# A change to a kernel

A Trainium2 kernel in raw Bass. Each change is traced through the code before it is run; then its result is given, and at the end why.

## The inputs

From the reference program:

~~~python
D_MODEL = 2048
BATCH = 1
SEQ = 256
DEPTH = 1
HEAD_DIM = 128
SB_HEADS = 8
DSA_HEADS = 8
IDX_HEADS = 16
IDX_DIM = 64
TOPK_MAX = 256
D_FF = 5632
CONV_WIDTH = 3
Q_BLOCK = 128
ROPE_THETA = 10000.0
NORM_EPS = 1e-6
N_MOD = 6
SB_WIDTH = SB_HEADS * HEAD_DIM
DSA_WIDTH = DSA_HEADS * HEAD_DIM
IDX_Q_WIDTH = IDX_HEADS * IDX_DIM
IN_SPLIT_SIZES = (SB_WIDTH, SB_WIDTH, SB_WIDTH, DSA_WIDTH, DSA_WIDTH, DSA_WIDTH,
                  IDX_Q_WIDTH, IDX_DIM, IDX_HEADS, D_MODEL, D_MODEL)
IN_WIDTH = 3 * SB_WIDTH + 3 * DSA_WIDTH + IDX_Q_WIDTH + IDX_DIM + IDX_HEADS + 2 * D_MODEL
N_META = 16
CONV_W = D_MODEL // 2
N_CONV_GROUPS = 16
CONV_K = 3
RWKV_W = D_MODEL // 2
HEAD_N = 64
N_RWKV_HEADS = RWKV_W // HEAD_N
DECAY_LORA = 96
AAA_LORA = 96
GATE_LORA = 256
FFN_K = 3
RMS_EPS = 1e-6
GN_EPS = 64e-5
DECAY_SCALE = math.exp(-0.5)
CONV_COLS = 3 * CONV_W
RWKV_COLS = 3 * RWKV_W + DECAY_LORA + AAA_LORA + GATE_LORA
IN_COLS = CONV_COLS + RWKV_COLS
def setup_inputs(seed=0):
    out = dict(first_inputs(seed))
    for name, value in second_inputs(seed + 1).items():
        if name != "x":
            out[name + "_2"] = value
    return out
def setup_inputs(seed=0):
    import zlib
    import numpy as np
    out = dict(_drawn_inputs(seed))
    spreads = {}
    factors = {'conv_b': 4.674,
     'w_decay_up_2': 8.0,
     'a_up_2': 3.4,
     'k_k_2': 8.0,
     'ln_x_w_2': 2.995,
     'ln_x_b_2': 7.735}
    for name, (base, spread) in spreads.items():
        noise = np.random.default_rng([zlib.crc32(name.encode()), seed]).standard_normal(out[name].shape)
        drawn = base * np.exp(spread * noise) if base else spread * noise
        out[name] = jnp.asarray(drawn.astype(out[name].dtype))
    for name, factor in factors.items():
        out[name] = (out[name] * factor).astype(out[name].dtype)
    return out
~~~

## The kernel

This version passes the check below. Parts that the changes do not touch are left out, as marked.

~~~python
import math
from contextlib import ExitStack
import numpy as np
import concourse.bass as bass
from concourse import mybir
F32 = mybir.dt.float32
F32R = mybir.dt.float32r
I32 = mybir.dt.int32
ACT = mybir.ActivationFunctionType
ALU = mybir.AluOpType
AX = mybir.AxisListType.X
P = 128
D = 2048
WORK = 18432
KD = D // P
T = 256
META = 16
NT = META + T
# ... lines 19 to 26 left out
SLOT = KH * UNIT
NSLOT = 4
LATE = 512
# ... lines 30 to 54 left out
KW = W // P
# ... lines 56 to 86 left out
    if phase in CROSSED and first(i) and u < 4:
# ... lines 88 to 90 left out
    return 2 if phase in CROSSED and first(i) and s == 0 else 2 * s + 1
# ... lines 92 to 98 left out
    count, before = [0] * NSLOT, {}
    for name, iters, units, slots, dmas in STREAM:
        before[name] = list(count)
# ... lines 102 to 105 left out
    count, before = 0, {}
    for name, iters, units, _, _ in STREAM:
        before[name] = count
# ... lines 109 to 152 left out
def build(nc, A, out):
    before, unit0 = landed_before(), units_before()
    with ExitStack() as ctx:
# ... lines 156 to 164 left out
        bank = ctx.enter_context(nc.psum_tensor("bank", [P, 8, 512], F32))
        ring = sb("ring", [P, NSLOT, SLOT])
        whi_at = cursor[0]
        whi = sb("whi", [P, 2, SLOT], F32R)
        wlo = sb("wlo", [P, 2, SLOT], F32R)
        res = sb("res", [P, KD, NT])
        hx_at = cursor[0]
        hx = sb("hx", [P, KD, 2, NT], F32R)
        hhi, hlo = hx[:, :, 0, :], hx[:, :, 1, :]
        hT = sb("hraw", [P, KD, 2, NT], at=hx_at)[:, :, 1, :]
# ... lines 175 to 182 left out
        consts = sb("consts", [P, cwidth])
# ... lines 184 to 191 left out
        rms = sb("rms", [P, NT], at=xs_at + 4 * 4 * NT)
        cums = sb("cums", [P, KW, NT], at=xs_at)
        squares = sb("squares", [P, KW, NT], at=xs_at)
        late_ring = sb("late_ring", [P, NSLOT, LATE], at=xs_at)
# ... lines 196 to 206 left out
        work = sb("work", [P, WORK])
# ... lines 208 to 216 left out
        def const(name):
            lo, hi = cw[name]
            return consts[:, lo:hi]
        def carve(*shapes, of=None):
            at, views, whole = 0, [], work if of is None else of
# ... lines 222 to 236 left out
        def weights(slot, k, n):
            return ring[:, slot, 0:k * n].rearrange("p (k n) -> p k n", k=k)
        def parts(u, k, n):
            return tuple(w[:, u % 2, 0:k * n].rearrange("p (k n) -> p k n", k=k) for w in (whi, wlo))
        params_in, consts_in = sem("params_in"), sem("consts_in")
        x_loaded = sem("x_loaded")
        landed = [sem(f"landed{s}") for s in range(NSLOT)]
        hi_done, lo_done, used = sem("hi_done"), sem("lo_done"), sem("used")
        x_hi, x_lo = sem("x_hi"), sem("x_lo")
        tile_done = sem("tile_done")
        h_scaled, h_hi, h_lo, h_meta = sem("h_scaled"), sem("h_hi"), sem("h_lo"), sem("h_meta")
        y_hi, y_lo = sem("y_hi"), sem("y_lo")
        ada_used = sem("ada_used")
        late_landed = [sem(f"late_landed{n}") for n in range(NSLOT)]
# ... lines 251 to 253 left out
        rms_ready, gated, gates_spilled, gates_landed = (
            sem(n) for n in ("rms_ready", "gated", "gates_spilled", "gates_landed"))
# ... lines 256 to 259 left out
        squared, summed, rooted = (sem(n) for n in ("squared", "summed", "rooted"))
# ... lines 261 to 272 left out
        c_landed, c_ready = sem("c_landed"), sem("c_ready")
# ... lines 274 to 297 left out
        def multiplied(eng, phase, u, i):
            eng.wait_ge(used, twice(phase, u, i) + 2)
        def twice(phase, u, i):
            return i * (2 * PLAN[phase][2]) + 2 * (unit0[phase] + u)
        def half_of(t, u, h, n):
            return t[:, u % 2, h * SLOT // 2:(h * SLOT + n) // 2]
        def round_half(phase, u, i, h, n=SLOT):
            if h == 0:
                arrived(nc.scalar, phase, u, i)
# ... lines 307 to 320 stand in the diff
        def is_split(pe, phase, u, h, i):
            pe.wait_ge(lo_done, twice(phase, u, i) + (h + 1))
        KI_N = KH * 144
        def first_half_read(eng, phase):
            eng.wait_ge(used, twice(phase, PLAN[phase][2] - 1, PLAN[phase][1] - 1) + 1)
        def all_read(eng, phase):
            multiplied(eng, phase, PLAN[phase][2] - 1, PLAN[phase][1] - 1)
        def ahead(split, phase, i, last):
# ... lines 329 to 341 left out
        def round_x(phase, u, i, srcs):
            if isinstance(i, int) and i == 0 and u < 2:
                pass
            else:
                nc.scalar.wait_ge(used, twice(phase, u, i) - 2)
# ... lines 347 to 352 left out
        def rest_x(phase, u, i, srcs):
            nc.vector.wait_ge(x_hi, x_number(phase, u, i) + 1)
            at = 0
            for src in srcs:
                n = src.shape[-1]
                last = nc.vector.tensor_tensor(xlo[:, u % 2, at:at + n], src, xhi[:, u % 2, at:at + n].bitcast(F32), ALU.subtract)
                at += n
            last.then_inc(x_lo, 1)
        def threefold(out_ap, a, b, start, stop):
            kw = dict(skip_group_check=True)
            nc.tensor.matmul(out_ap, a[0], b[0], start=start, stop=False, **kw)
            nc.tensor.matmul(out_ap, a[0], b[1], start=False, stop=False, **kw)
            return nc.tensor.matmul(out_ap, a[1], b[0], start=False, stop=stop, **kw)
        def twofold(b, a, x, start, stop):
            kw = dict(skip_group_check=True)
# ... lines 368 to 378 left out
        mergedT = work[:, 4 * KW * T:6 * KW * T].rearrange("p (k t) -> p k t", k=KD)
        angles = lowT[:, 4:8, :]
        turns = lowT[:, 8:12, :]
        qiT = lowT[:, 4:12, :]
        kiT = lowT[:, 12, :]
        relu = lowT[:, 13:16, :].rearrange("p a t -> p (a t)")
        posf = lowT[:, 12, :]
        posi = lowT[:, 13, :].bitcast(I32)
        small = small[:, 0, :]
        c_all = work[:, 6 * KW * T - 5 * LATE:6 * KW * T - 5 * LATE + D]
        c_chunk = [work[:, WORK - 2 * LATE:WORK - LATE], work[:, WORK - LATE:WORK]]
        c_late = c_chunk + [consts[:, cw["past"][0]:cw["past"][0] + LATE], work[:, WORK - 3 * LATE:WORK - 2 * LATE]]
        yb_at = KW * T
        gate_a = work[:, 0:KD * T].rearrange("p (a t) -> p a t", a=KD)
        def ada_tile(u):
            return work[:, u % ADA_SLOTS * D:(u % ADA_SLOTS + 1) * D]
        wo_ring = work[:, 0:NSLOT * LATE].rearrange("p (a n) -> p a n", a=NSLOT)
        past, seen = const("past"), const("seen")
        assert UP_END <= WORK - 3 * LATE
        gates_at = 2 * 8 * T + KD * T + 2 * KD * T
        gates = work[:, gates_at:gates_at + 2 * T].rearrange("p (a t) -> p a t", a=2)
        assert gates_at + 4 * T <= WORK - 2 * LATE
        ropeA, ropeB = work[:, gates_at:gates_at + 2 * T], work[:, gates_at + 2 * T:gates_at + 4 * T]
        QI_BANK = [1, 2, 0, 1]
# ... lines 403 to 416 left out
        tiles = work[:, 0:7 * KW * NT].rearrange("p (k t) -> p k t", k=7 * KW)
# ... lines 418 to 425 left out
        raM, bM, kM, vM = carve((8, 2, C), (8, C), (8, C), (8, C), of=ring[:, 0:2, :].rearrange("p a n -> p (a n)"))
        NMs = (NM0, NM1)
        NL_meta, TT_meta, G_meta = carve((8, P), (8, C), (8, C), of=ring[:, 2, :])
        NM_meta, = carve((8, C), of=ring[:, 3, :])
# ... lines 430 to 439 left out
        spare_const = consts[:, cw["past"][0]:cw["seen"][1]]
# ... lines 441 to 470 left out
        gate_store = nc.dram_tensor("gate_store", (P, KD, T), F32).ap()
        block = ctx.enter_context(nc.Block())
        def phase_end(eng, n, meet=True, stands_for=1):
            eng.drain().then_inc(phase_done, stands_for)
            if meet:
                eng.wait_ge(phase_done, 3 * n)
        @block.sync
        def _(sp):
# ... lines 479 to 506 stand in the diff
                    return lo_done, twice(name, u, i) + 2
                def body(i):
                    for u in range(per):
                        if first(i) and u < slots:
                            if free[u] is not None:
                                sp.wait_ge(*free[u])
                        else:
                            sp.wait_ge(*read(u - slots, i))
                        for dst, src in units(u, i):
                            sp.dma_start(dst, src).then_inc(landed[u % slots], 16)
                repeat(sp, count, body)
                for s in range(slots):
                    free[s] = read(per - slots + s, count - 1)
# ... lines 520 to 537 left out
            phase("sb", halves_of("sb", A["w_in"], lambda s: SB_OFF + s * W, UNIT))
            wv = feature_major(A["w_in"])
# ... lines 540 to 545 left out
            phase("qi", halves_of("qi", A["w_in"], lambda s: QI_OFF + s * UNIT, 0))
            phase("dsa", halves_of("dsa", A["w_in"], lambda s: DSA_OFF + s * W, UNIT))
            def merge_units(u, i):
                if u >= 2:
                    return half_unit(A["w_oab"], u, u, i * UNIT)
                return half_unit(A["w_in"], u, u, i * UNIT + (GATE_OFF + D))
            phase("merge", merge_units)
            phase("wo", row_units(A["w_oab"]))
            def up_units(name, w):
                return halves_of(name, w, lambda s: (s % 2) * F + (s // 2) * UNIT, 2 * UNIT)
            phase("up", up_units("up", A["w_up"]))
            phase("down", row_units(A["w_down"]))
            w2 = A["w_in_2"]
# ... lines 559 to 565 left out
            sp.wait_ge(*free[3])
            sp.dma_start(ring[0:LORA, 3, 0:W], A["w_decay_up_2"]).then_inc(lora_landed, 16)
            sp.dma_start(ring[0:LORA, 3, W:2 * W], A["a_up_2"]).then_inc(lora_landed, 16)
            phase("conv2", halves_of("conv2", w2, lambda s: s * W, UNIT))
            sp.wait_ge(loraup_tiles, 2 * KW)
            sp.wait_ge(w1_done, 1)
            sp.dma_start(weights(3, 2, W), feature_major(A["g_up_2"])).then_inc(lora_landed, 16)
            free[3] = (gate_tiles, KW)
            free[0] = free[1] = (tok_done, 4)
            free[2] = (y_done, 1)
            def mix_units(u, i):
                v = feature_major(A["w_out_2"])[:, 2 * u:2 * u + 2, :]
                return [(weights(u % NSLOT, 2, W), v[:, :, i * W:(i + 1) * W])]
            phase("mix2", mix_units)
            phase("up2", up_units("up2", A["w_gate_up_2"]))
            phase("down2", row_units(A["w_down_2"]))
            multiplied(sp, "up2", PLAN["up2"][2] - 1, PLAN["up2"][1] - 1)
            sp.dma_start(g_rows[:], A["g_rows"]).then_inc(params_in, 16)
            for b in range(8):
                t, q = b // 4, b % 4
                sp.wait_ge(tile_done, TOLD["result"] + b + 1)
                sp.dma_start(out[:, t, q * 512:(q + 1) * 512], weighed[:, b, :]).then_inc(stored, 16)
            sp.wait_ge(stored, 8 * 16)
        norms = {"act": 0, "pe": 0, "dve": 0}
        squares_made = {"act": 0, "pe": 0}
        def take_turned(quarter, b, copy):
            t, f = quarter // 2, 4 * (quarter % 2 * 2 + b)
            return copy(x1[:, f:f + 4, t * P:(t + 1) * P], bank[:, 6 + b, :].rearrange("p (k d) -> p k d", k=4))
        def row_made(eng, b):
            if b in (5, 7):
                eng.wait_ge(used, twice("down2", PLAN["down2"][2] - 1, PLAN["down2"][1] - 1) + (b - 3) // 2)
            else:
                eng.wait_ge(f_done, 6 * (KF - 1) + (1, 2, 3, 4, 5, None, 6)[b])
        def square_tiles(n, ks, src, ready=None):
            for k in ks:
                if ready:
                    ready(k)
                squares_made["act"] += 1
                nc.scalar.activation(sq[:, k, 0:n], src(k), ACT.Square).then_inc(squared, 1)
        def load_root_table():
            n = norms["act"]
            nc.scalar.activation(root_table[:, n:n + 1], epsc[:, 0:1], ACT.Sqrt)
        def norm_root(act, n):
            norms["act"] += 1
            act.wait_ge(summed, norms["act"])
            nc.scalar.activation(rms[:, 0:n], bank[:, 0, 0:n], ACT.Sqrt, scale=1.0 / D, bias=epsc[:, 0:1]).then_inc(rooted, 1)
        def norm_pe(pe, n, free=None, free_squares=1, added=False):
            if free:
                pe.wait_ge(*free)
# ... lines 615 to 624 left out
        def root_of_groups(act, n, norm):
            width, _ = token_groups(n)
            norms["act"] += 1
            act.wait_ge(summed, 2 * norm)
            nc.scalar.activation(rms[:, 0:width], bank[:, 0, 0:width], ACT.Sqrt, scale=1.0 / D, bias=epsc[:, 0:1]).then_inc(rooted, 1)
        def sums_by_group(pe, n, free, free_squares=1, added=False):
            width, starts = token_groups(n)
            pe.wait_ge(*free)
# ... lines 633 to 635 left out
            for k in ks:
                pe.wait_ge(squared, made + max(KD // 2 + 1 if added else free_squares, k + 1))
                for g, at in enumerate(starts):
                    last = nc.tensor.matmul(bank[32 * g:32 * g + 32, 0, 0:width], ones[:, 0:32], sq[:, k, at:at + width],
                                            start=k == 0, stop=k == KD - 1, skip_group_check=True)
            last.then_inc(summed, 1)
        def spread_groups(pe, n, norm):
            width, starts = token_groups(n)
            pe.wait_ge(rms_ready, norm + 1)
            for g, at in enumerate(starts):
                last = nc.tensor.matmul(bank[:, 7, at:at + width], const("ident")[:, 32 * g:32 * g + 1].to_broadcast([P, P]), rms[:, 0:width],
                                        start=True, stop=True, skip_group_check=True)
            last.then_inc(summed, 1)
        def inverse_of_groups(dve, n):
            width, _ = token_groups(n)
            norms["dve"] += 1
            dve.wait_ge(rooted, norms["dve"])
            nc.vector.reciprocal(rms[:, 0:width], rms[:, 0:width]).then_inc(rms_ready, 1)
        handed = {"act": 0, "dve": 0}
        def hand_act(n, shift=None, before_last=None, beside={}):
            m = handed["act"]
            handed["act"] += 1
            for k in range(KD):
# ... lines 659 to 663 left out
                if shift is None:
                    ins = nc.scalar.activation(hhi[:, k, 0:n], hT[:, k, 0:n], ACT.Copy)
                else:
                    ins = nc.scalar.activation(hhi[:, k, 0:n], hT[:, k, 0:n], ACT.Identity, bias=shift[:, k:k + 1])
                ins.then_inc(h_hi, 1)
        def hand_scaled(src, g, n, k):
            nc.vector.scalar_tensor_tensor(hT[:, k, 0:n], src[:, k, :], g[:, k:k + 1], bank[:, 7, 0:n], ALU.mult, ALU.mult)\
                .then_inc(h_scaled, 1)
        def hand_rest(n, shift, k):
            nc.vector.wait_ge(h_hi, KD * handed["dve"] + k + 1)
            nc.vector.scalar_tensor_tensor(hlo[:, k, 0:n], hT[:, k, 0:n], shift[:, k:k + 1],
                                           hhi[:, k, 0:n].bitcast(F32), ALU.add, ALU.subtract).then_inc(h_lo, 1)
        x1 = res[:, :, META:NT]
        h1 = (hhi[:, :, 0:T], hlo[:, :, 0:T])
        hx1 = hx[:, :, :, 0:T]
        @block.tensor
        def _(pe):
            pe.wait_ge(ones_set, 1)
            norm_pe(pe, T)
            handed_on = [0]
            def keep_warm(b, count):
                for _ in range(count):
                    nc.tensor.matmul(bank[:, b, 0:T], ones[:], consts[:, 0:T], start=True, stop=True)
            def tile_handed(k):
                pe.wait_ge(h_lo, KD * (handed_on[0] - 1) + k + 1)
            def hand_over(quarter):
# ... lines 690 to 703 stand in the diff
            def halves(quarter, k=KH):
                return range(quarter % 2 * (k // 2), (quarter % 2 + 1) * (k // 2))
            def project(phase, n, i, token_major, dst, between=None):
                for quarter in range(4):
                    half = quarter // 2
                    if first(i) and n == 0 and quarter == 0 and phase == "sb":
                        pe.wait_ge(gated, 1)
                    is_split(pe, phase, 2 * n + half, quarter % 2, i)
                    w = parts(half, KH, UNIT)
                    for t in range(2):
                        tt = slice(t * P, (t + 1) * P)
                        for k in halves(quarter):
                            kk_ = half * KH + k
                            to, start, stop = bank[:, dst, t * T:(t + 1) * T], kk_ == 0 and t == 0, half == 1 and k == KH - 1
                            if token_major:
                                a, b = [x[:, kk_, tt] for x in h1], [x[:, k, :] for x in w]
                            else:
                                a, b = [x[:, k, tt] for x in w], [x[:, kk_, :] for x in h1]
                            last = threefold(to, a, b, start, stop)
                    last.then_inc(used, 1)
# ... lines 724 to 765 left out
            for quarter in range(4):
                half = quarter // 2
                is_split(pe, "ki", half, quarter % 2, 0)
                w = [half_of(x, half, quarter % 2, KI_N).rearrange("p (k n) -> p k n", k=KH // 2) for x in (whi, wlo)]
                tiles_in = [(k, quarter * (KH // 2) + k) for k in range(KH // 2)]
                for k, kk_ in tiles_in:
                    threefold(bank[:, 0, 0:T], [x[:, k, 0:P] for x in w], [x[:, kk_, :] for x in h1], kk_ == 0, kk_ == KD - 1)
                for k, kk_ in tiles_in:
                    last = threefold(bank[0:IDX_HEADS, 0, T:2 * T], [x[:, k, P:144] for x in w], [x[:, kk_, :] for x in h1],
                                     False, kk_ == KD - 1)
                last.then_inc(used, 1)
# ... lines 777 to 790 left out
            for s in range(4):
                pe.wait_ge(*qi_free[s])
                for quarter in range(4):
                    half = quarter // 2
                    is_split(pe, "qi", 2 * s + half, quarter % 2, 0)
                    w = parts(half, KH, UNIT)
                    for t in range(2):
                        for k in halves(quarter):
                            kk_ = half * KH + k
                            last = threefold(bank[:, QI_BANK[s], t * T:(t + 1) * T], [x[:, k, t * P:(t + 1) * P] for x in w],
                                             [x[:, kk_, :] for x in h1], kk_ == 0 and t == 0, kk_ == KD - 1)
                    last.then_inc(used, 1)
# ... lines 803 to 852 left out
            def merge(i):
# ... lines 854 to 857 left out
                for quarter in range(4):
                    half = quarter // 2
                    is_split(pe, "merge", half, quarter % 2, i)
                    w = parts(half, KH, UNIT)
                    for t in range(2):
                        for k in halves(quarter):
                            kk_ = half * KH + k
                            last = threefold(bank[:, GATE_B, t * T:(t + 1) * T], [x[:, k, t * P:(t + 1) * P] for x in w],
                                             [x[:, kk_, :] for x in h1], kk_ == 0 and t == 0, kk_ == KD - 1)
                    last.then_inc(used, 1)
# ... lines 868 to 871 left out
                for s, b in enumerate((OUT_A, OUT_B)):
# ... lines 873 to 875 left out
                    for h in range(2):
# ... lines 877 to 884 left out
                        last.then_inc(used, 1)
            repeat(pe, 8, merge)
            phase_end(pe, 6, meet=False, stands_for=4)
            def quarter_of_pair(phase, s, u, quarter, i, rhs, width, free, wide=False):
# ... lines 889 to 913 left out
                last.then_inc(used, 1)
# ... lines 915 to 919 left out
            def token_sums(n):
                pe.wait_ge(tok_squared, KD * n)
                cols = slice(0 if n == 1 else MIX_AT, NT)
                for k in range(KD):
                    part = slice(k % 4 * 32, k % 4 * 32 + 32)
                    last = nc.tensor.matmul(bank[part, 6, cols], ones[:, 0:32], tok_squares[:, k, cols], start=k < 4, stop=k >= KD - 4,
                                            skip_group_check=True)
# ... lines 927 to 974 left out
            def by_rows_to_tokens(phase, bank_free):
                _, count, per, _, _ = PLAN[phase]
                def body(i):
                    for u in range(per):
                        pe.wait_ge(x_lo, x_number(phase, u, i) + 1)
                        for t in range(2):
                            a = [xs[:, u % 2, n, t * P:(t + 1) * P] for n in range(2)]
                            for q in range(4):
# ... lines 983 to 988 left out
                                last.then_inc(used if t == 1 and q % 2 else f_done, 1)
                repeat(pe, count, body)
            def by_rows(phase, bank_free):
                _, count, per, _, _ = PLAN[phase]
                def body(i):
                    for u in range(per):
                        pe.wait_ge(x_lo, x_number(phase, u, i) + 1)
                        b = [xs[:, u % 2, n, 0:T] for n in range(2)]
                        for h in range(2):
# ... lines 998 to 1004 left out
                            last.then_inc(used, 1)
# ... lines 1006 to 1019 left out
            linear("up", lambda s: (hx1, T, True), free=lambda i, q: pe.wait_ge(joined, i * 8 + (q - 7)))
# ... lines 1021 to 1315 left out
            gup = ring[:, 3, 0:2 * W].rearrange("p (k n) -> p k n", k=2)
# ... lines 1317 to 1358 left out
            def mix(i):
                for u in range(8):
                    pe.wait_ge(x_lo, x_number("mix2", u, i) + 1)
                    w = parts(u, 2, W)
                    for k in range(2):
                        is_split(pe, "mix2", u, k, i)
                        for m in range(KW):
# ... lines 1366 to 1370 left out
                            last = threefold(bank[:, m, 0:NMIX], [x[:, k, m * P:(m + 1) * P] for x in w],
                                             [x[:, u % 2, k * NMIX:(k + 1) * NMIX] for x in (xhi, xlo)], u == 0 and k == 0,
                                             u == 7 and k == 1)
                        last.then_inc(used, 1)
# ... lines 1375 to 1386 left out
            def pair_read(b):
                if b // 2 % 2 == 0:
                    pe.wait_ge(gate_scaled, 40 + b // 4 * 2 + b % 2 + 1)
                else:
                    pe.wait_ge(joined, UP_TILES + 40 + b // 4 * 2 + b % 2 + 1)
            by_rows_to_tokens("down2", pair_read)
            phase_end(pe, 22, meet=False)
            phase_end(pe, 23)
# ... lines 1395 to 1407 stand in the diff
            def modulation(k):
                act.wait_ge(ada_used, 2 * k + 2)
                nc.scalar.activation(mod[:, 0, k:k + 1], mod[:, 0, k:k + 1], ACT.Identity, bias=param("b_ada", k))
                step(nc.scalar.activation(gain[:, 0, k:k + 1], mod[:, 1, k:k + 1], ACT.Identity, scale=param("g_mix", k),
                                          bias=mod[:, 2, k:k + 1]))
# ... lines 1413 to 1419 stand in the diff
                        nc.scalar.activation(c_chunk[n], c_all[:, n * LATE:(n + 1) * LATE], ACT.Copy).then_inc(c_ready, 1)
                act.wait_ge(h_scaled, k + 1)
                h_of = dict(scale=gain[:, 0, k:k + 1], bias=mod[:, 0, k:k + 1])
                nc.scalar.activation(hhi[:, k, 0:T], hT[:, k, 0:T], ACT.Identity, **h_of)
                nc.scalar.activation(hT[:, k, 0:T], hT[:, k, 0:T], ACT.Identity, **h_of).then_inc(h_hi, 1)
                if k + 1 < KD:
                    modulation(k + 1)
            handed["act"] += 1
            round_unit("sb", 0, 0)
            for q in range(2):
                act.wait_ge(used, twice("ga", KD - 1, 0) + q + 1)
                nc.scalar.activation(gate_a[:, q * KW:(q + 1) * KW, :].rearrange("p a t -> p (a t)"),
                                     bank[:, 4 * q:4 * q + 4, :].rearrange("p b t -> p (b t)"), ACT.Sigmoid).then_inc(gated, 1)
                if q == 0:
                    round_unit("sb", 1, 0)
            act.wait_ge(gated, 2)
            act.dma_start(gate_store, gate_a).then_inc(gates_spilled, 16)
# ... lines 1437 to 1456 left out
            def sb(i, last):
                if not first(i):
                    step.begin(i - 1, 2)
                round_unit("sb", 2, i)
                round_unit("sb", 3, i)
# ... lines 1462 to 1470 left out
                round_unit("sb", 4, i)
                round_unit("sb", 5, i)
# ... lines 1473 to 1479 left out
                ahead(round_unit, "sb", i, last)
# ... lines 1481 to 1491 left out
            ahead(round_unit, "ki", 0, True)
            sb_weights(4)
            for u in range(2, 8):
                round_unit("qi", u, 0)
                if u == 3:
                    attended(4, o_done, yaT)
            def head_relus(h0, h1):
                for h in range(h0, h1):
# ... lines 1500 to 1515 left out
            round_unit("dsa", 0, 0)
            head_relus(0, 8)
            round_unit("dsa", 1, 0)
            head_relus(8, 12)
            def dsa(i, last):
                round_unit("dsa", 2, i)
                if first(i):
                    head_relus(12, 16)
                round_unit("dsa", 3, i)
                if not first(i):
                    dsa_exps(i)
                round_unit("dsa", 4, i)
                round_unit("dsa", 5, i)
                if not first(i):
                    dsa_turned(i)
                ahead(round_unit, "dsa", i, last)
# ... lines 1532 to 1539 left out
            def merge(i, last):
                if first(i):
                    act.wait_ge(y_lo, 1)
                    for n in range(2, NCHUNK):
                        act.dma_start(c_late[n], A["c_rows"][:, n * LATE:(n + 1) * LATE]).then_inc(c_landed, 16)
# ... lines 1545 to 1548 left out
                round_unit("merge", 2, i)
                if first(i):
                    act.wait_ge(c_landed, 48)
# ... lines 1552 to 1556 left out
                round_unit("merge", 3, i)
# ... lines 1558 to 1568 left out
                ahead(round_unit, "merge", i, last)
# ... lines 1570 to 1575 left out
            def by_rows_act(phase, src, made):
                _, count, per, _, _ = PLAN[phase]
                def body(i, last):
                    if first(i):
                        act.wait_ge(*made)
                    for u in range(2, per):
                        round_x(phase, u, i, src(u, i))
                        round_unit(phase, u, i)
                    for u in range(2):
                        if not last:
                            round_x(phase, u, i + 1, src(u, i + 1))
                            round_unit(phase, u, i + 1)
# ... lines 1588 to 1594 left out
            square_tiles(T, range(KD), lambda k: x1[:, k, :], lambda k: act.wait_ge(tile_done, TOLD["wo"] + k + 1))
            root_of_groups(act, T, 1)
            round_half("up", 1, 0, 1)
            act.dma_start(res[:, :, 0:META], A["metaT"]).then_inc(x_loaded, 16)
# ... lines 1599 to 1651 left out
            nc.scalar.activation(hhi[:, :, 0:META], hT[:, :, 0:META], ACT.Copy).then_inc(h_meta, 1)
            by_rows_act("down", lambda u, i: [tile(actT, i * 4 + u)], (acted, KF))
            phase_end(act, 10, meet=False)
            def hand_raw(ready, src, dst, g, then=None):
                for f in range(KD):
                    act.wait_ge(tile_done, ready + f + 1)
                    nc.scalar.activation(dst(hhi, f), src(f), ACT.Copy, scale=g[:, f:f + 1]).then_inc(h_hi, 1)
# ... lines 1659 to 1821 left out
            round_half("mix2", 0, 0, 0)
# ... lines 1823 to 1825 left out
            round_half("mix2", 0, 0, 1)
            phase_end(act, 17, meet=False)
            def mix(i, last):
                def src(u):
                    return [yconv[:, k, MIX_AT:NT] if k < KW else zr[:, k - KW, MIX_AT:NT] for k in (2 * u, 2 * u + 1)]
                if first(i):
                    for u in range(2):
                        round_x("mix2", u, i, src(u))
                    round_unit("mix2", 1, 0)
                for u in range(2, 8):
# ... lines 1836 to 1838 left out
                    round_unit("mix2", u, i)
                    if last and u == 4:
                        square_tiles(NMIX, range(KW), lambda k: mixT[:, k, MIX_AT:NT], lambda k: act.wait_ge(evac["mix2"], k + 1))
                if last:
                    load_root_table()
                    round_unit("up2", 0, 0)
                    round_half("up2", 1, 0, 0)
                else:
                    for u in range(2):
                        round_x("mix2", u, i + 1, src(u))
                        round_unit("mix2", u, i + 1)
            rotated(act, 2, mix)
            phase_end(act, 18, meet=False)
            square_tiles(NMIX, range(KW, KD), lambda k: mixT[:, k, MIX_AT:NT], lambda k: act.wait_ge(evac["mix2"], k + 1))
            root_of_groups(act, NMIX, 2)
            round_half("up2", 1, 0, 1)
            phase_end(act, 19, meet=False)
            hand_raw(TOLD["mixed"], lambda f: with_halo(res, f), with_halo, param("g_pre_ffn"))
# ... lines 1857 to 1878 left out
            for b in range(8):
# ... lines 1880 to 1882 left out
                if b % 4 == 3:
                    act.wait_ge(f_squared, b + 1)
                    step(nc.scalar.activation(f_squares[:, 0, 0:4], f_sums[:, 4 * t:4 * t + 4], ACT.Copy, accum_out=f_means[:, t:t + 1]))
                    nc.scalar.activation(f_means[:, t:t + 1], f_means[:, t:t + 1], ACT.Sqrt, scale=1.0 / D, bias=epsc[:, 0:1])\
                        .then_inc(rooted, 1)
            phase_end(act, 23)
        @block.vector
        def _(dve):
# ... lines 1891 to 1916 left out
            def ada_sum(u):
                dve.wait_ge(ada_landed[u % ADA_SLOTS], 16 * (u // ADA_SLOTS + 1))
                row = ada_tile(u)
                nc.vector.scalar_tensor_tensor(row, row, 1.0, c_all, ALU.mult, ALU.mult,
                                               accum_out=mod[:, u % 2, u // 2:u // 2 + 1]).then_inc(ada_used, 1)
            def scale_tile(k):
                nc.vector.tensor_tensor(hT[:, k, 0:T], x1[:, k, :], rms[:, 0:T], ALU.mult).then_inc(h_scaled, 1)
            ada_sum(0)
# ... lines 1925 to 1946 stand in the diff
            rest_unit("sb", 1, 0)
            dve.wait_ge(consts_in, 32)
            phase_end(dve, 1, meet=False)
            phase_end(dve, 2, meet=False)
            turn(0)
            turn(1)
            dve.wait_ge(c_ready, 3)
            def late_sum(before, j, c, cs, at, ring_=late_ring):
                n = j % NSLOT
                dve.wait_ge(late_landed[n], before * (16 // NSLOT) + 16 * (j // NSLOT + 1))
# ... lines 1957 to 1985 left out
            def sb_differences(i):
                for e in range(2):
                    dve.wait_ge(s_done, i * 2 + (e - 1))
                    nc.vector.tensor_tensor(s_b[:, e, :], s_a[:, e, :], bank[:, 6 + e, 0:384], ALU.subtract)\
# ... lines 1990 to 2041 left out
            for s in range(3):
# ... lines 2043 to 2045 left out
                rest_half("qi", 2 * s + 3, 0, 0)
                rope_tile(2 * s)
                rest_half("qi", 2 * s + 3, 0, 1)
                rope_tile(2 * s + 1)
                if s < 2:
                    rest_half("qi", 2 * s + 4, 0, 0)
                if s < 2:
                    rest_half("qi", 2 * s + 4, 0, 1)
            score, other = s_a[:, 0, :], s_a[:, 1, :]
            def head_scores(h0, h1):
                for h in range(h0, h1):
# ... lines 2057 to 2144 left out
            nc.vector.tensor_tensor(yas[:, :, 1, :], yaT, yas[:, :, 0, :].bitcast(F32), ALU.subtract).then_inc(y_lo, 1)
            def y_rest(h):
                ks = slice(h * KW // 2, (h + 1) * KW // 2)
                dve.wait_ge(y_hi, 2 + h)
                nc.vector.tensor_tensor(ybs[:, ks, 1, :], ybT[:, ks, :], ybs[:, ks, 0, :].bitcast(F32), ALU.subtract).then_inc(y_lo, 1)
# ... lines 2150 to 2214 left out
            def add_gated(phase, gate):
                for f in range(KD):
# ... lines 2217 to 2220 left out
                    nc.vector.scalar_tensor_tensor(x1[:, f, :], bank[:, f // 2, (f % 2) * T:(f % 2 + 1) * T], gate[:, f:f + 1],
                                                   x1[:, f, :], ALU.mult, ALU.add).then_inc(tile_done, 1)
# ... lines 2223 to 2328 left out
            dve.wait_ge(x_loaded, 32)
            meta_gain = gp.unsqueeze(2).to_broadcast([P, KD, META])
            nc.vector.tensor_tensor(hT[:, :, 0:META], res[:, :, 0:META], meta_gain, ALU.mult).then_inc(h_scaled, 1)
# ... lines 2332 to 2334 left out
            def rest_raw(src, dst, g, k):
                dve.wait_ge(h_hi, KD * handed["dve"] + k + 1)
                nc.vector.scalar_tensor_tensor(dst(hlo, k), src(k), g[:, k:k + 1], dst(hhi, k).bitcast(F32),
                                               ALU.mult, ALU.subtract).then_inc(h_lo, 1)
# ... lines 2339 to 2342 left out
            for at in range(KD + 3):
# ... lines 2344 to 2348 left out
                if at < KD:
                    nc.vector.scalar_tensor_tensor(x1[:, at, :], bank[:, at // 2, (at % 2) * T:(at % 2 + 1) * T], mod[:, 5, at:at + 1],
                                                   x1[:, at, :], ALU.mult, ALU.add).then_inc(tile_done, 1)
# ... lines 2352 to 2411 left out
            def beside_conv2(k):
# ... lines 2413 to 2424 left out
                elif k == 8:
                    dve.wait_ge(kk_rooted, 1)
                    nc.vector.reciprocal(per_head, per_head).then_inc(kk_inverse, 1)
# ... lines 2428 to 2434 left out
                elif k == 20:
# ... lines 2436 to 2440 left out
                    nc.vector.tensor_tensor(lw[:, :, 0:META], cums[:, :, 0:META], lw[:, :, 0:META], ALU.subtract).then_inc(cum_done, 1)
# ... lines 2442 to 2585 left out
            dve.wait_ge(lo_done, twice("conv2", 5, 3) + 2)
# ... lines 2587 to 2674 left out
            nc.vector.reciprocal(y_heads, y_heads).then_inc(kk_inverse, 1)
# ... lines 2676 to 2714 left out
            def add_mixed(at):
# ... lines 2716 to 2719 left out
                if 0 <= k < KD:
                    step.wait()
                    nc.vector.tensor_tensor(res[:, k, MIX_AT:NT], res[:, k, MIX_AT:NT], mixT[:, k, MIX_AT:NT], ALU.add).then_inc(tile_done, 1)
# ... lines 2723 to 2773 left out
            def inverse(t):
                dve.wait_ge(rooted, norms["dve"] + t + 1)
# ... lines 2776 to 2798 left out
        def _(pool):
            pool.wait_ge(phase_done, 3 * 2)
            def late_loads(before, count, row, starts=False, ring_=late_ring):
                for j in range(count):
                    if not starts or j >= NSLOT:
                        pool.wait_ge(late_used, before + (j + 1 - NSLOT))
# ... lines 2805 to 2807 left out
                    nc.gpsimd.dma_start(ring_[:, j % NSLOT:j % NSLOT + 1, :], v[:, :, c * LATE:(c + 1) * LATE])\
                        .then_inc(late_landed[j % NSLOT], 16)
# ... lines 2810 to 2817 left out
            pool.wait_ge(consts_in, 32)
# ... lines 2819 to 2823 left out
            pool.wait_ge(lo_done, twice("conv2", 3, 3) + 2)
# ... lines 2825 to 2827 left out
            pool.wait_ge(lo_done, twice("conv2", 4, 3) + 2)
            nc.gpsimd.memset(vM, 0.0).then_inc(zeroed, 1)
            for g in range(NG):
                for l in range(levels(g)):
# ... lines 2832 to 2834 left out
                    if n == 1:
                        pool.wait_ge(used, twice("conv2", 5, 3) + 2)
# ... lines 2837 to 2917 left out
~~~

## The check

Each version is built for the chip and then run in the instruction-level simulator with its race detector on. The run must end, and the outputs must be finite and agree with the reference within bounds. A version can fail by a data race, a semaphore race, a deadlock, NaN or inf, wrong values, a read of memory that it has not written, or a refusal by the build. The simulator fills memory that was never written with NaN and refuses most reads of bytes that still belong to an earlier tile.

## Change 1, to the kernel above

~~~diff
--- before.py
+++ after.py
@@ -307,14 +307,14 @@
             if unit0[phase] or u >= 2 or not isinstance(i, int) or i:
                 nc.scalar.wait_ge(used, twice(phase, u, i) + (h - 3))
             nc.scalar.activation(half_of(whi, u, h, n), ring[:, u % PLAN[phase][3], h * n // 2:(h + 1) * n // 2], ACT.Copy)\
-                .then_inc(hi_done, 1)
+                .then_inc(hi_done, 2 if phase == "ga" else 1)
         def round_unit(phase, u, i, n=SLOT):
             for h in range(2):
                 round_half(phase, u, i, h, n)
         def rest_half(phase, u, i, h, n=SLOT):
             nc.vector.wait_ge(hi_done, twice(phase, u, i) + (h + 1))
             nc.vector.tensor_tensor(half_of(wlo, u, h, n), ring[:, u % PLAN[phase][3], h * n // 2:(h + 1) * n // 2],
-                                    half_of(whi, u, h, n).bitcast(F32), ALU.subtract).then_inc(lo_done, 1)
+                                    half_of(whi, u, h, n).bitcast(F32), ALU.subtract).then_inc(lo_done, 2 if phase == "ga" else 1)
         def rest_unit(phase, u, i, n=SLOT):
             for h in range(2):
                 rest_half(phase, u, i, h, n)
@@ -479,28 +479,27 @@
             def ada_row(u):
                 f = u % 2 * KD + u // 2
                 return feature_major(A["w_ada_turned"])[:, f:f + 1, :]
-            sp.dma_start(c_all, A["c_rows"]).then_inc(c_landed, 16)
             def load_ada(u):
                 if u >= ADA_SLOTS:
                     sp.wait_ge(ada_used, u - ADA_SLOTS + 1)
                 sp.dma_start(ada_tile(u).unsqueeze(1), ada_row(u)).then_inc(ada_landed[u % ADA_SLOTS], 16)
+            sp.dma_start(res[:, :, META:NT], A["xT"]).then_inc(x_loaded, 16)
+            sp.dma_start(c_all, A["c_rows"]).then_inc(c_landed, 16)
             load_ada(0)
             load_ada(1)
-            sp.dma_start(res[:, :, META:NT], A["xT"]).then_inc(x_loaded, 16)
             sp.dma_start(params[:], A["params"]).then_inc(params_in, 16)
             for k in range(KD):
                 if k >= NSLOT:
-                    sp.wait_ge(lo_done, twice("ga", k - NSLOT, 0) + 2)
+                    sp.wait_ge(used, twice("ga", k - NSLOT, 0) + 2)
                 sp.dma_start(weights(k % NSLOT, 1, D), feature_major(A["w_in"])[:, k:k + 1, GATE_OFF:GATE_OFF + D])\
                     .then_inc(landed[k % NSLOT], 16)
                 for u in (2 * k + 2, 2 * k + 3):
                     if u < 2 * KD:
                         load_ada(u)
-                if k == 4:
-                    sp.dma_start(consts[:], A["consts"]).then_inc(consts_in, 16)
+            sp.dma_start(consts[:], A["consts"]).then_inc(consts_in, 16)
             sp.wait_ge(ada_used, 2 * KD)
             sp.dma_start(posi, A["pos"]).then_inc(consts_in, 16)
-            free = [(lo_done, twice("ga", KD - NSLOT + s, 0) + 2) for s in range(NSLOT)]
+            free = [(used, twice("ga", KD - NSLOT + s, 0) + 2) for s in range(NSLOT)]
             def phase(name, units):
                 _, count, per, slots, _ = PLAN[name]
                 def read(u, i):
@@ -690,14 +689,16 @@
                 pe.wait_ge(h_lo, KD * (handed_on[0] - 1) + (quarter + 1) * (KD // 4))
             handed_on[0] += 1
             for k in range(KD):
-                for h in range(2):
-                    is_split(pe, "ga", k, h, 0)
-                    if h == 0:
-                        tile_handed(k)
-                    for m in range(h * KW, (h + 1) * KW):
-                        last = threefold(bank[:, m // 2, (m % 2) * T:(m % 2 + 1) * T], [x[:, k % 2, m * P:(m + 1) * P] for x in (whi, wlo)],
-                                         [x[:, k, :] for x in h1], k == 0 and m % 2 == 0, False)
-                    last.then_inc(used, 1)
+                is_split(pe, "ga", k, 0, 0)
+                tile_handed(k)
+                for m in range(KW):
+                    last = threefold(bank[:, m // 2, (m % 2) * T:(m % 2 + 1) * T], [x[:, k % 2, m * P:(m + 1) * P] for x in (whi, wlo)],
+                                     [x[:, k, :] for x in h1], k == 0 and m % 2 == 0, False)
+                last.then_inc(used, 1)
+                for m in range(KW, KD):
+                    last = nc.tensor.matmul(bank[:, m // 2, (m % 2) * T:(m % 2 + 1) * T], ring[:, k % NSLOT, m * P:(m + 1) * P],
+                                            hT[:, k, 0:T], start=k == 0 and m % 2 == 0, stop=False, skip_group_check=True)
+                last.then_inc(used, 1)
             pe.wait_ge(consts_in, 32)
             phase_end(pe, 1, meet=False)
             phase_end(pe, 2, meet=False)
@@ -1395,13 +1396,14 @@
         @block.scalar
         def _(act):
             step = Steps(act, act_step)
+            act.wait_ge(x_loaded, 16)
+            square_tiles(T, range(KW), lambda k: x1[:, k, :])
             act.wait_ge(c_landed, 16)
             nc.scalar.activation(c_all, c_all, ACT.Silu).then_inc(c_ready, 1)
             act.wait_ge(ones_set, 1)
-            act.wait_ge(x_loaded, 16)
             load_root_table()
-            square_tiles(T, range(KD), lambda k: x1[:, k, :])
-            round_unit("ga", 0, 0)
+            square_tiles(T, range(KW, KD), lambda k: x1[:, k, :])
+            round_half("ga", 0, 0, 0)
             norm_root(act, T)
             act.wait_ge(params_in, 16)
             act.wait_ge(rms_ready, 1)
@@ -1413,7 +1415,7 @@
             modulation(0)
             for k in range(KD):
                 if k:
-                    round_unit("ga", k, 0)
+                    round_half("ga", k, 0, 0)
                 if k == 2:
                     act.wait_ge(c_ready, 1)
                     for n in range(2):
@@ -1925,22 +1927,20 @@
             ada_sum(1)
             dve.wait_ge(params_in, 16)
             nc.vector.scalar_tensor_tensor(mod[:, 2, :], param("b_ada", KD, 2 * KD), 1.0, param("g_mix"), ALU.add, ALU.mult)
+            norms["dve"] += 1
+            dve.wait_ge(rooted, norms["dve"])
+            nc.vector.reciprocal(rms[:, 0:T], rms[:, 0:T]).then_inc(rms_ready, 1)
+            dve.wait_ge(rms_ready, 1)
             for k in range(KD):
-                if k + 1 < KD:
+                if 0 < k < KD - 1:
                     ada_sum(2 * k + 2)
-                if k:
-                    scale_tile(k)
-                rest_unit("ga", k, 0)
-                if k == 0:
-                    norms["dve"] += 1
-                    dve.wait_ge(rooted, norms["dve"])
-                    nc.vector.reciprocal(rms[:, 0:T], rms[:, 0:T]).then_inc(rms_ready, 1)
-                    ada_sum(3)
-                    dve.wait_ge(rms_ready, 1)
-                    scale_tile(0)
+                scale_tile(k)
+                rest_half("ga", k, 0, 0)
                 dve.wait_ge(h_hi, k + 1)
                 nc.vector.tensor_tensor(hlo[:, k, 0:T], hT[:, k, 0:T], hhi[:, k, 0:T].bitcast(F32), ALU.subtract).then_inc(h_lo, 1)
-                if 0 < k < KD - 1:
+                if k == 0:
+                    ada_sum(2)
+                if k < KD - 1:
                     ada_sum(2 * k + 3)
             handed["dve"] += 1
             rest_unit("sb", 0, 0)
~~~

### Trace

1. Hunks in order.
- `round_half`/`rest_half`: increments of `hi_done` and `lo_done` become 2 in phase "ga".
- SP: x is loaded before `c_all`. Ring slots of "ga" are released by `used` instead of `lo_done`, as is `free`. The consts load moves after the k loop.
- PE: in "ga", m = 0..7 stay threefold from whi/wlo. m = 8..15 become one fp32 matmul of `ring[:, k % NSLOT, ...]` with `hT[:, k, 0:T]`, into banks 4..7.
- ACT: the first 8 squares move before Silu, and only half 0 of each "ga" unit is rounded.
- DVE: the reciprocal moves before the loop, only half 0 is subtracted, and the `ada_sum` calls are rearranged.

2. Counts of the split. W is 1024, so KW = 8. SLOT is 8 * 256 = 2048, and `half_of(.., 0, SLOT)` is columns 0:1024, exactly m = 0..7.
- Unit 0: ACT takes `hi_done` to 2. DVE waits for 1, then takes `lo_done` to 2. PE waits for `lo_done` >= 1.
- Unit 7: `hi_done` reaches 16 against a wait for 15, and PE waits for `lo_done` >= 15.
- Unit 15: both reach 32. "sb" has `unit0` 16, so `twice("sb",0,0)` = 32 and its first waits are for 33. The doubled increments keep the base exact.

3. Do whi and wlo get overwritten early? `round_half("ga", 2, 0, 0)` waits for `used` >= 4 - 3 = 1, the increment of unit 0's last threefold. That matmul is the last reader of slot 0, half 0. For "sb" unit 0, half 0 waits for 29, which is unit 14's first increment (28 + 1). Half 1 waits for 30 and no longer has a "ga" reader. The wlo writes follow `hi_done`, so they inherit the same order.

4. Is a ring slot landed when PE reads it directly? PE waits for `lo_done`, raised by DVE after `hi_done`, raised by ACT after `arrived`. The unit comes as one DMA for the whole slot, so columns 1024:2048 are in as well. For release, k = 4 waits for `used` >= 2, from the last fp32 matmul of unit 0. The Trainium skill states that matmuls complete in program order, and PE issued it only after waiting on DVE's reading, which followed ACT's. At k = 15 the wait is for 2*11 + 2 = 24, the end of unit 11. The ring is safe.

5. Are the new operands legal? Stationary [128,128] fp32 and moving [128,256] fp32 are both in SBUF, and the output is half a 2 KiB bank. `start` is set at k = 0 for even m only. Odd m finds its bits cleared and overwrites, as the skill's `has_written` rule gives. Mixed passes never meet in one bank: m 0..7 are banks 0..3 and m 8..15 are banks 4..7.

6. What is in `hT[:, k, 0:T]` when PE reads it? The declarations are `hhi, hlo = hx[:, :, 0, :], hx[:, :, 1, :]` and `hT = sb("hraw", [P, KD, 2, NT], at=hx_at)[:, :, 1, :]`. Both tensors have the same base, shape and 4-byte elements, and both views take index 1. So `hT[:, k]` and `hlo[:, k]` are the same bytes. Trip k = 0:
- DVE `scale_tile(0)` writes x * rms there and raises `h_scaled`.
- ACT writes the rounded h into `hhi`, then full h into `hT` in place, and raises `h_hi` to 1.
- DVE waits for `h_hi` >= 1 and runs `nc.vector.tensor_tensor(hlo[:, k, 0:T], hT[:, k, 0:T], hhi[:, k, 0:T].bitcast(F32), ALU.subtract)`. Its output covers its own first input, so the bytes now hold h minus its rounded part. Then `h_lo` = 1.
- PE `tile_handed(0)` waits for `h_lo` >= 1 and only then issues the matmuls.

PE therefore multiplies by the residual, never by h. The same holds at k = 7 (`h_lo` >= 8) and k = 15 (`h_lo` >= 16).

7. Might the high part enter banks 4..7 elsewhere in "ga"? The new loop for m in `range(KW, KD)` has only the one matmul, and `hhi` enters only through `h1` in the first loop. So banks 4..7 receive W times the rounding residual, a tiny fraction of the true sum. ACT then applies Sigmoid at q = 1 on `bank[:, 4:8]` and writes `gate_a[:, 8:16]`, giving values near 0.5 whatever the token. These are spilled to `gate_store`. The lines that load them back are left out, but the name and the `gates_landed` semaphore show them serving the merge. This is finite and ordered by semaphores, so no race marks it.

8. Could something stop earlier? ada counts: DVE runs sums 0, 1 before the loop, 2, 3 at k = 0, and 4, 5 at k = 1. At k = 14 it runs 30, 31, and at k = 15 none, 32 in all. ACT's `modulation(1)` waits for 4 and is met at the end of DVE trip 0. `modulation(15)` waits for 32 and is met in trip 14. DVE's wait on `rooted` needs squares, the PE sum and ga unit 0 landed, none of which needs `ada_sum(2)`. SP at k = 4 needs PE unit 0, which needs only DVE and ACT trip 0. No cycle appears.

9. The early squares wait for `x_loaded` 16. The epsc reader `load_root_table` still follows `ones_set`. Squares still total 16. Whether `sq` shares bytes with another buffer lies in left-out lines. The consts load now comes after the loop, and the printed readers wait for `consts_in`. `keep_warm` reads consts, but the printed hand-over does not call it.

10. Is h perhaps intact by chance of timing? PE cannot start the tile before `h_lo` is raised by the overwriting instruction itself, so the residual is read on every schedule. Nothing found raises a race, a hang or NaN ahead of it. The forecast is a complete run whose gate A for features 1024..2047 sits near 0.5, so the outputs would differ from the reference.

Verdict before the run: it gives wrong values (chance of passing: 3 in 100).

### Result

The version read memory that it had not written, or went out of bounds.

~~~text
RuntimeError: Attempt to read data for sbuf tensor hraw_54 (id: 11) accessed memory that's potentially conflicting with
  - hx_53 (line 159, 
~~~

## Trying a fix

Step 6 found this aliasing. hraw_54 (id 11) is the storage of hT, and hx_53 that of hlo; the message is cut after hx_53's "line 159,". The repair keeps full h outside hx, in wlo's second halves, which "ga" leaves unused, through an F32 alias as with hraw.

~~~diff
--- before.py
+++ after.py
@@ -167,5 +167,10 @@
         whi_at = cursor[0]
         whi = sb("whi", [P, 2, SLOT], F32R)
+        wlo_at = cursor[0]
         wlo = sb("wlo", [P, 2, SLOT], F32R)
+        h_full = sb("h_full", [P, 2, SLOT], at=wlo_at)
+        def full_tile(k):
+            at = SLOT // 2 + k // 2 % 4 * T
+            return h_full[:, k % 2, at:at + T]
         res = sb("res", [P, KD, NT])
         hx_at = cursor[0]
@@ -698,5 +703,5 @@
                 for m in range(KW, KD):
                     last = nc.tensor.matmul(bank[:, m // 2, (m % 2) * T:(m % 2 + 1) * T], ring[:, k % NSLOT, m * P:(m + 1) * P],
-                                            hT[:, k, 0:T], start=k == 0 and m % 2 == 0, stop=False, skip_group_check=True)
+                                            full_tile(k), start=k == 0 and m % 2 == 0, stop=False, skip_group_check=True)
                 last.then_inc(used, 1)
             pe.wait_ge(consts_in, 32)
@@ -1424,5 +1429,5 @@
                 h_of = dict(scale=gain[:, 0, k:k + 1], bias=mod[:, 0, k:k + 1])
                 nc.scalar.activation(hhi[:, k, 0:T], hT[:, k, 0:T], ACT.Identity, **h_of)
-                nc.scalar.activation(hT[:, k, 0:T], hT[:, k, 0:T], ACT.Identity, **h_of).then_inc(h_hi, 1)
+                nc.scalar.activation(full_tile(k), hT[:, k, 0:T], ACT.Identity, **h_of).then_inc(h_hi, 1)
                 if k + 1 < KD:
                     modulation(k + 1)
@@ -1938,5 +1943,5 @@
                 rest_half("ga", k, 0, 0)
                 dve.wait_ge(h_hi, k + 1)
-                nc.vector.tensor_tensor(hlo[:, k, 0:T], hT[:, k, 0:T], hhi[:, k, 0:T].bitcast(F32), ALU.subtract).then_inc(h_lo, 1)
+                nc.vector.tensor_tensor(hlo[:, k, 0:T], full_tile(k), hhi[:, k, 0:T].bitcast(F32), ALU.subtract).then_inc(h_lo, 1)
                 if k == 0:
                     ada_sum(2)
~~~

PE and DVE now read full h from bytes that only ACT writes during "ga". Four tiles of 256 fill each half of 1024. A tile is reused after eight units, behind the used wait in round_half. The "sb" writes of units 0 and 1, half 1, follow used 30 and 32, the ends of units 14 and 15. No space or count is added. The risks are the overlapping alias and the moved squares, whose place is not printed. Chance of passing: 80 in 100.

The patched version passed the check.

The run confirms the cause: once PE read h outside `hx`, the refusal was gone and no second fault showed; the patched version was not run on a chip. It cures the fault, since PE multiplies by h itself and not by the residual. It adds no wait and keeps the single fp32 matmul per m, giving up only the idle second halves of `wlo`. The moved squares and loads are not proven one by one.

## Why change 1 failed

The deciding rule, that most reads of bytes which now belong to another tensor are refused, comes from the check's text and the message. Before the change, the printed "ga" code read `hT[:, k, 0:T]` only on ACT and DVE, no later than the instruction that writes `hlo`, and PE read those bytes only as `hlo`, through `h1`.

A chip would be harmed too (not run). By the code's own order PE would read only the residual, so banks 4 to 7 and half of `gate_a` would be wrong.

The trace in hindsight. Step 6 found the right bytes and the right order, but steps 7 and 10 turned them into the wrong outcome. Step 7 says "This is finite and ordered by semaphores, so no race marks it". The order does rule out a race, but the step leaves out the refusal of the read, and step 10 then falsely forecasts "a complete run". Both assume that the simulator lets the read through and only the final comparison fails.

Step 6 had quoted both declarations, and with them a write under one tensor followed by a read under the other. Set beside the check's text, that was enough to place the refusal at PE's first trip, before any Sigmoid. The recounts of steps 2, 3 and 8 hold, and the patched version, which keeps those counts and orders, passed.

To carry over. When a change makes an engine read a tensor that shares its address with another, list the last write to those bytes and the name it used. If the last writer used the other name, expect this simulator to refuse the read, even where semaphores order it after that write.
